# A change to a kernel

A Trainium2 kernel in Tile. Each change is traced through the code before it is run; then its result is given, and at the end why.

## The inputs

From the reference program:

~~~python
D_MODEL = 1024
BATCH = 1
SEQ = 128
DEPTH = 2
DEC_BATCH = 1
DEC_SEQ = 256
PAST_LEN = 128
GRID_W = 64
MLA_HEADS = 6
MLA_NOPE = 64
MLA_ROPE = 32
MLA_QK = MLA_NOPE + MLA_ROPE
MLA_V = 64
Q_LORA = 256
KV_LORA = 128
NA_HEADS = 6
NA_HD = 64
NA_KR = 8
NA_KW = 16
DF_HEADS = 4
DF_HD = 64
DF_QK = 32
MLA_W = MLA_HEADS * MLA_V
NA_W = NA_HEADS * NA_HD
DF_W = DF_HEADS * DF_HD
MIX_W = MLA_W + NA_W + DF_W
SPLIT_SIZES = (Q_LORA, KV_LORA, MLA_ROPE, NA_W, NA_W, NA_W, DF_W, DF_W, DF_W)
IN_COLS = Q_LORA + KV_LORA + MLA_ROPE + 3 * NA_W + 3 * DF_W
D_FF = -(-8 * D_MODEL // (3 * 256)) * 256
ROPE_BASE = 10000.0
EPS = 1e-6
Q_BLOCK = 128
NEG = -1e30
kernel_name = 'hybrid_mla_natten_diff_dit_step'
~~~

The reference program's inputs, by name, type and shape:

~~~text
x_prompt: float32 [1, 128, 1024]
x_sample: float32 [1, 256, 1024]
cache_mla_ckv: float32 [1, 2, 128, 128]
cache_mla_krope: float32 [1, 2, 128, 32]
cache_na_k: float32 [1, 2, 6, 128, 64]
cache_na_v: float32 [1, 2, 6, 128, 64]
cache_df_k: float32 [1, 2, 4, 128, 64]
cache_df_v: float32 [1, 2, 4, 128, 64]
c: float32 [1, 1024]
c_ctx: float32 [1024]
w_mod: float32 [2, 1024, 6144]
b_mod: float32 [2, 6144]
g_mix: float32 [2, 1024]
w_in: float32 [2, 1024, 2336]
g_qa: float32 [2, 256]
w_uq: float32 [2, 256, 576]
g_kva: float32 [2, 128]
w_ukv: float32 [2, 128, 768]
g_mla_q: float32 [2, 96]
g_mla_k: float32 [2, 96]
g_na_q: float32 [2, 64]
g_na_k: float32 [2, 64]
na_rpb: float32 [2, 6, 15, 31]
g_df_q: float32 [2, 32]
g_df_k: float32 [2, 32]
df_lq1: float32 [2, 32]
df_lk1: float32 [2, 32]
df_lq2: float32 [2, 32]
df_lk2: float32 [2, 32]
g_df_sub: float32 [2, 64]
w_out: float32 [2, 1024, 1024]
g_ffn: float32 [2, 1024]
w_gate: float32 [2, 1024, 2816]
w_up: float32 [2, 1024, 2816]
w_down: float32 [2, 2816, 1024]
~~~

## The kernel

This version passes the check below. Parts that the changes do not touch are left out, as marked.

~~~python
import math
from contextlib import ExitStack
import numpy as np
import concourse.bass as bass
import concourse.tile as tile
from concourse import mybir
from concourse._compat import with_exitstack
F32 = mybir.dt.float32
F32R = mybir.dt.float32r
AF = mybir.ActivationFunctionType
ALU = mybir.AluOpType
AX = mybir.AxisListType
P = 128
DM = 1024
KD = DM // P
NT = 384
NL = 256
# ... lines 18 to 23 left out
GRID_W = 64
CHUNKS = ((0, 416), (416, 384), (800, 384), (1184, 384), (1568, 512), (2080, 256))
PC_BMOD, PC_GMIX, PC_GFFN, PC_GQA, PC_GKVA, PC_NAQ, PC_NAK, PC_SUB, PC_MQ, PC_MK, PC_W = (
    0, 48, 56, 64, 66, 67, 68, 69, 70, 71, 72)
PR_MQ, PR_MK, PR_NAK, PR_DQ, PR_DK, PR_KVA, PR_L, PR_W = 0, 96, 192, 256, 288, 320, 448, 576
CA_CKV, CA_KR, CA_NAK, CA_NAV, CA_DFK, CA_DFV, CA_W = 0, 128, 160, 544, 928, 1184, 1440
KEY0 = {"P": 0, 0: 128, 1: 256, 2: 384}
@with_exitstack
def trunk(ctx: ExitStack, tc, xT_d, cv_d, pcol_d, prow_d, cache_d, dfk_d, rope_d, bias_d, ident_d,
          w_mod, w_in, w_uq, w_ukv, w_out, w_gate, w_up, w_down, yT_d, new_d):
    nc = tc.nc
    PSUM = bass.MemoryType.PSUM
    cst = ctx.enter_context(tc.tile_pool(name="cst", bufs=1))
    act = ctx.enter_context(tc.tile_pool(name="act", bufs=1))
    par = ctx.enter_context(tc.tile_pool(name="par", bufs=1))
    raw = ctx.enter_context(tc.tile_pool(name="raw", bufs=3))
    wsp = ctx.enter_context(tc.tile_pool(name="wsp", bufs=3))
    sm = ctx.enter_context(tc.tile_pool(name="sm", bufs=4))
    ps_m = ctx.enter_context(tc.tile_pool(name="ps_m", bufs=1, space=PSUM))
    cnt = [0]
    def nm(s):
        cnt[0] += 1
        return f"{s}_{cnt[0]}"
    def bank(pool, tag):
        return pool.tile([P, 512], F32, tag=tag, name=nm(tag))
    pools = {}
    def phase(name, **tags):
        if "es" in pools:
            pools["es"].close()
            pools.clear()
        pools["es"] = e = ExitStack()
        for t, n in tags.items():
            pools[t] = e.enter_context(tc.tile_pool(name=f"ps_{name}_{t}", bufs=n, space=PSUM))
    def acc(tag="a"):
        return bank(pools[tag], tag)
    def small(n):
        return sm.tile([P, 16], F32, tag="small", name=nm("small"), bufs=32)[:, :n]
    def tps():
        return bank(pools["t"], "t")
# ... lines 63 to 74 left out
    ident = cst.tile([P, P], F32, name="ident")
# ... lines 76 to 80 left out
    def load(src, shape):
        r = raw.tile([P, 2048], F32, tag="raw", name=nm("raw"))
        n = 1
        for s in shape:
            n *= s
        v = r[:, :n]
        if len(shape) == 2:
            v = v.rearrange("p (a b) -> p a b", a=shape[0])
        nc.sync.dma_start(v, src)
        return v
    def split(src, shape):
        a, b = shape
        hi = wsp.tile([P, 1024], F32R, tag="wh", name=nm("wh"))[:, :a * b].rearrange("p (a b) -> p a b", a=a)
        lo = wsp.tile([P, 1024], F32R, tag="wl", name=nm("wl"))[:, :a * b].rearrange("p (a b) -> p a b", a=a)
        nc.scalar.activation(hi, src, AF.Copy)
        nc.vector.tensor_tensor(lo, src, hi.bitcast(F32), op=ALU.subtract)
        return hi, lo
    w_order, w_ready, w_next = [], {}, [0]
    raws = {}
    def w_raw(key, src, shape):
        if key not in raws:
            raws[key] = load(src, shape)
# ... lines 103 to 113 stand in the diff
                        for sub, ww in ((0, w),) if w is not None else ((0, w_gate), (1, w_up)):
                            w_order.append(((name, l, mb + m, sub), (name, l, mb, sub),
                                            ww[l, :, mb * P:(mb + 2) * P].rearrange("(k p) c -> p k c", p=P), [KD, 256],
                                            slice(0, KD), slice(m * P, (m + 1) * P), (KD, P)))
            for m in range(KD):
                for kb in range(0, KF, 11):
# ... lines 120 to 123 left out
    def w_get(*key, ahead=2):
        want = next(i for i, o in enumerate(w_order) if o[0] == key)
        while w_next[0] <= min(want + ahead, len(w_order) - 1):
            k, rk, src, rs, ks, cs, shape = w_order[w_next[0]]
            r = w_raw(rk, src, rs)
            w_ready[k] = split(r[:, ks, cs], shape)
            w_next[0] += 1
        return w_ready.pop(key)
    def mm3(out, sh, sl, mh, ml, first, last):
        nc.tensor.matmul(out, sh, mh, start=first, stop=False)
        nc.tensor.matmul(out, sh, ml, start=False, stop=False)
        nc.tensor.matmul(out, sl, mh, start=False, stop=last)
    mods = [cst.tile([P, 48, 2], F32, name=f"mod{l}") for l in range(DEPTH)]
    aff = [cst.tile([P, 2, KD, 2], F32, name=f"aff{l}") for l in range(DEPTH)]
# ... lines 138 to 149 stand in the diff
                for i in range(2):
                    nc.sync.dma_start(t[:, i], w_mod[l, kb * P:(kb + 2) * P, cols[2 * i]:cols[2 * i] + 512].rearrange("(k p) c -> p k c", p=P))
                ws = [[t[:, g // 2, k, (g % 2) * n:(g % 2) * n + n] for g in range(4)] for k in range(2)]
            for k in range(kn):
                for g in range(4):
                    nc.tensor.matmul(pm[32 * g:32 * g + 32, :n], sv[:, kb + k, :], ws[k][g],
                                     start=(kb + k == 0), stop=(kb + k == KD - 1), tile_position=(0, 32 * g))
            yield
        ev = sm.tile([P, 512], F32, tag="mev", name=nm("mev"), bufs=1)
        nc.scalar.activation(ev[:, :n], pm[:, :n], AF.Copy)
        nb = n // P
        pt = tps().rearrange("p (b r) -> p b r", r=P)
        for b in range(nb):
            nc.tensor.transpose(pt[:, b, :], ev[:, b * P:(b + 1) * P], ident)
        for g in range(4):
            c0 = cols[g] // P
            nc.vector.tensor_tensor(
# ... lines 167 to 174 stand in the diff
    def mod_steps(n):
        while n > 0 and mod_q:
            try:
                next(mod_q[0])
                n -= 1
# ... lines 180 to 187 stand in the diff
            aff[l][:, i, k0:k1], mods[l][:, c0 + k0:c0 + k1, :], 1.0,
            pcol[l][:, g0 + k0:g0 + k1].unsqueeze(2).to_broadcast([P, k1 - k0, 2]), op0=ALU.add, op1=ALU.mult)
    STREAMS = ((0, NL, 0), (NL, NT, 1))
    def norm_add(st, k):
        sq = sm.tile([P, NT], F32, tag="row", name=nm("sq"), bufs=6)
        nc.scalar.activation(sq, xT[:, k, :], AF.Square)
        if k == 0:
            st["acc"] = sq
        elif k < KD - 1:
# ... lines 197 to 209 stand in the diff
        nc.gpsimd.tensor_tensor(rs, ms, mhalf[:, :3], op=ALU.pow)
# ... lines 211 to 219 stand in the diff
            nc.vector.tensor_tensor(t, xT[:, k, :], bc, op=ALU.mult)
            for a, b, v in STREAMS:
                nc.vector.tensor_scalar(t[:, a:b], t[:, a:b], aff[l][:, 0, k, v:v + 1],
                                        mods[l][:, k, v:v + 1], op0=ALU.mult, op1=ALU.add)
            nc.scalar.activation(hh[:, k, :], t, AF.Copy)
            nc.vector.tensor_tensor(hl[:, k, :], t, hh[:, k, :].bitcast(F32), op=ALU.subtract)
# ... lines 226 to 240 left out
    def bc3(ap, n):
        return ap.unsqueeze(2).to_broadcast([P, ap.shape[1], n])
    def bcm(ap, n):
        return ap.unsqueeze(1).to_broadcast([P, n, ap.shape[1]])
# ... lines 245 to 251 left out
        nc.vector.tensor_tensor(out, out, tmp, op=ALU.add)
    w_plan()
    for l in range(DEPTH):
        pc = pcol[l]
        phase(f"in{l}", z=4, u=2, t=1)
        if l == 0:
            nst = {}
# ... lines 259 to 275 stand in the diff
        wk = es.enter_context(tc.tile_pool(name=f"wk{l}", bufs=2))
        def tok(n=576, dt=F32):
            return wk.tile([P, 576], dt, tag="tok", name=nm("tok"), bufs=6)[:, :n]
        def heads(ap, h):
            return ap.rearrange("p (h d) -> p h d", h=h)
# ... lines 281 to 295 stand in the diff
            g = prow[:, off:off + 32]
            nc.vector.tensor_tensor(tb[:, :, 0, :], rope[:, :, 0, :], bcm(g, 2), op=ALU.mult)
            t5, r5 = (v[:, :, 1, :].rearrange("p t (h s e) -> p t h s e", h=2, s=2) for v in (tb, rope))
            g4 = g.rearrange("p (h s e) -> p h s e", h=2, s=2)
            for s in range(2):
                nc.vector.tensor_tensor(t5[:, :, :, s, :], r5[:, :, :, s, :],
# ... lines 302 to 304 left out
        lp = sm.tile([P, 2, 32], F32, tag="lp", name=nm("lp"), bufs=1)
        lq = prow[:, PR_L:PR_L + 128].rearrange("p (a b c) -> p a b c", a=2, b=2)
        nc.vector.tensor_tensor(lp, lq[:, :, 0, :], lq[:, :, 1, :], op=ALU.mult)
        ls = small(2)
        nc.vector.tensor_reduce(ls, lp, axis=AX.X, op=ALU.add)
        le = small(2)
# ... lines 311 to 316 stand in the diff
        def pump(n):
# ... lines 318 to 327 stand in the diff
                    for k in range(2):
                        mm3(z[t][:, :n], hh[:, kb + k, s], hl[:, kb + k, s], wh[:, k, :], wl[:, k, :],
# ... lines 330 to 336 stand in the diff
        mskr = ws.tile([P, 4], F32, name=f"mskr{l}")
        nc.vector.tensor_copy(ckT[:, 0:P], cache[:, CA_CKV:CA_CKV + P])
        mla = [units(3, 96) for _ in range(2)]
        vm = ws.tile([P, 4, 6, 64], F32, name=f"vm{l}")
        def key_rope(i, src, tab):
            junk = wk.tile([P, 8, 32], F32, tag="rt", name=nm("rt"), bufs=3)
# ... lines 343 to 350 left out
        def done_a(t, z):
            ms = small(2)
            junk = tok()
            nc.scalar.activation(junk[:, 0:256], z[:, 0:256], AF.Square, scale=1.0 / 16, accum_out=ms[:, 0:1])
            nc.scalar.activation(junk[:, 256:384], z[:, 256:384], AF.Square, scale=128.0 ** -0.5, accum_out=ms[:, 1:2])
            rs = small(2)
# ... lines 357 to 367 left out
            def transposes():
                pt = tps()
                for j in range(3):
                    nc.tensor.transpose(pt[:, j * P:(j + 1) * P], n[:, j * P:(j + 1) * P], ident)
                for j in range(2):
                    nc.scalar.activation(cqT[:, j, t * P:(t + 1) * P], pt[:, j * P:(j + 1) * P], AF.Copy,
                                         scale=pc[:, PC_GQA + j:PC_GQA + j + 1])
                nc.scalar.activation(ckT[:, KEY0[t]:KEY0[t] + P], pt[:, 256:384], AF.Copy, scale=pc[:, PC_GKVA:PC_GKVA + 1])
            todo.append(transposes)
        def heads_T(which, n, c0, col):
            def half(j):
                pt = tps()[:96, :NT].rearrange("p (h t) -> p h t", h=3)
# ... lines 380 to 387 stand in the diff
            ms = small(6)
            for c in range(2):
                zq = acc("u")
                for k in range(2):
                    nc.tensor.matmul(zq[:, :288], cqT[:, k, s], wuq[:, k, c * 288:(c + 1) * 288], start=(k == 0), stop=(k == 1))
                junk = tok()
                nc.scalar.activation(junk[:, :288], zq[:, :288], AF.Square)
                nc.vector.tensor_reduce(ms[:, 3 * c:3 * c + 3], heads(junk[:, :288], 3), axis=AX.X, op=ALU.add)
                zz.append(zq)
# ... lines 397 to 412 stand in the diff
            zz = []
            ms = small(6)
            for c in range(2):
                zk = acc("u")
                nc.tensor.matmul(zk[:, :384], ckT[:, k0:k0 + P], wukv[:, c * 384:(c + 1) * 384], start=True, stop=True)
                zv = heads(zk[:, :384], 3)
                jv = heads(tok(192), 3)
                nc.scalar.activation(jv, zv[:, :, 0:64], AF.Square, scale=96.0 ** -0.5)
                nc.vector.tensor_reduce(ms[:, 3 * c:3 * c + 3], jv, axis=AX.X, op=ALU.add)
                nc.scalar.activation(vm[:, i, 3 * c:3 * c + 3, :], zv[:, :, 64:128], AF.Copy)
                zz.append(zv)
            rs = small(6)
            rsqrt(rs, ms, mskr[:, i:i + 1])
            n = heads(tok(), 6)
            for c in range(2):
# ... lines 428 to 440 stand in the diff
                nc.scalar.activation(junk, z[:, :384], AF.Square, scale=1.0 if which == 0 else 0.125)
                ms = small(6)
                nc.vector.tensor_reduce(ms, heads(junk, 6), axis=AX.X, op=ALU.add)
                rs = small(6)
                rsqrt(rs, ms, 64 * EPS if which == 0 else EPS)
                n = tok(384)
                nc.vector.tensor_tensor(heads(n, 6), heads(z[:, :384], 6), bc3(rs, 64), op=ALU.mult)
                if which == 1 and t == 2:
                    nk = tok(384)
                    nc.gpsimd.tensor_tensor(heads(nk, 6), heads(n, 6), bcm(prow[:, PR_NAK:PR_NAK + 64], 6), op=ALU.mult)
                    nc.gpsimd.dma_start(new_d[l, :, CA_NAK:CA_NAK + 384], nk)
                def transposes():
                    pt = tps()[:, :NT].rearrange("p (h t) -> p h t", h=3)
                    for j in range(3):
                        nc.tensor.transpose(pt[:, j, :], n[:, j * P:(j + 1) * P], ident)
                    if which == 0:
# ... lines 457 to 466 stand in the diff
                nc.gpsimd.dma_start(new_d[l, :, CA_NAV:CA_NAV + 384], vn[:, 3].rearrange("p h d -> p (h d)"))
        g1(3, done_nv, 2)
        dfo = []
        def done_d(t, z):
            if not dfo:
                pump(len(todo))
                dfo.append(ws.tile([P, 3, 16, 32], F32, tag="m2", name=nm("dfo")))
            junk = tok(512)
# ... lines 475 to 478 left out
            rs = small(16)
# ... lines 480 to 483 left out
            for i, (tb, off) in enumerate((("dq", PR_DQ), ("dk", PR_DK))):
                hs = slice(8 * i, 8 * i + 8)
                if t < 2:
                    tmp = wk.tile([P, 8, 32], F32, tag="rt", name=nm("rt"), bufs=3)
                    rot_into(dfo[0][:, t, hs, :], n[:, hs, :], 8, tabs[tb][:, t], tmp)
                else:
# ... lines 490 to 503 stand in the diff
        ol = act.tile([P, KD, NT], F32R, tag="hl", name=nm("ol"))
# ... lines 505 to 527 stand in the diff
            st = {}
            def lat(i, t):
                def s1():
                    if i == 0 and t == 0:
                        st["pT"] = [wk.tile([P, 3, NL], F32, tag="pT", name=nm("pT"), bufs=4) for _ in range(2)]
                        if biased:
                            st["bias"] = wk.tile([P, 2, 6, 64], F32, tag="bias", name=nm("bias"))
                            nc.sync.dma_start(st["bias"], bias_d[l, :, h0:h0 + 2])
                    ps = acc("s")[:, :NT]
                    nc.tensor.matmul(ps, qs[i][:, t * P:(t + 1) * P], ks[i][:, 0:NT], start=True, stop=True)
                    if biased:
# ... lines 539 to 547 stand in the diff
                return s1, s2, None
            def own():
                def s1():
                    maps = []
                    for i in range(2):
                        if biased or i == 0:
# ... lines 554 to 562 stand in the diff
                def s3():
                    po = acc("o")
                    for b in range(3):
                        for i in range(2):
                            nc.tensor.matmul(po[64 * i:64 * i + 64, 0:NL], v[:, b, h0 + i, :], st["pT"][i][:, b, :],
                                             start=(b == 0), stop=(b == 2), tile_position=(0, 64 * i))
# ... lines 569 to 579 left out
        def df_unit(h):
            qd, kd = dfu[h] = units(2, P, F32R)
# ... lines 582 to 584 left out
            nc.scalar.activation(kd[:, :, 0:P], kc, AF.Copy)
            nc.vector.tensor_tensor(kd[64:, :, 0:P], kc[64:], kd[64:, :, 0:P].bitcast(F32), op=ALU.subtract)
            def tile_T(t):
                src = dfo[0][:, t].rearrange("p (i a) d -> p i a d", i=2)[:, :, 2 * h:2 * h + 2, :]
                sts = []
                for i in range(2):
# ... lines 591 to 597 stand in the diff
                def second():
                    pt = tps().rearrange("p (i a t) -> p i a t", i=2, a=2)
                    for i in range(2):
                        for a in range(2):
                            w = sts[i][:, a, 1 - i:5 - i, :].rearrange("p s d -> p (s d)")
                            nc.tensor.matmul(pt[:, i, a, :], w, identr, start=True, stop=True)
# ... lines 604 to 613 left out
        def df_steps(h):
            st = {}
            def part(t):
                nk = NT if t < 2 else P
                nb = nk // P
                def s1():
                    qd, kd = dfu[h]
                    while ready[h]:
                        pump(1)
# ... lines 623 to 645 stand in the diff
                def s3():
# ... lines 647 to 656 stand in the diff
                    rsqrt(rs, ms, EPS)
                    if h % 2 == 0:
# ... lines 659 to 665 stand in the diff
                            kt = 6 + h // 2
                            nc.scalar.activation(oh[:, kt, :], pt, AF.Copy, scale=subg)
                            nc.vector.scalar_tensor_tensor(ol[:, kt, :], pt, subg, oh[:, kt, :].bitcast(F32),
                                                           op0=ALU.mult, op1=ALU.subtract)
                        todo.append(last)
# ... lines 671 to 673 left out
        def mla_pair(j):
            hs = [2 * j, 2 * j + 1]
# ... lines 676 to 679 left out
        at = {}
        for j in range(2):
            mla_pair(j)
        at[len(steps)] = 0
        mla_pair(2)
        at[len(steps)] = 1
        na_pair(0)
        df_steps(0)
        at[len(steps)] = 2
        na_pair(1)
        df_steps(1)
        at[len(steps)] = 3
# ... lines 692 to 698 stand in the diff
                df_unit(at[i])
            if i < len(steps):
                steps[i][0]()
            if 2 <= i < len(steps) + 2:
                steps[i - 2][1]()
# ... lines 704 to 727 stand in the diff
        sh2 = mods[l][:, 24:32, :]
        nc.scalar.activation(fh[:, :, NT:], sh2, AF.Copy)
        nc.vector.tensor_tensor(fl[:, :, NT:], sh2, fh[:, :, NT:].bitcast(F32), op=ALU.subtract)
# ... lines 731 to 736 stand in the diff
                wh, wl = w_get("gu", l, m, sub)
                po = acc()
# ... lines 739 to 761 stand in the diff
            for kb in (0, 6, 11, 17):
                wh, wl = w_get("down", l, m, kb)
                for k in range(6 if kb in (0, 11) else 5):
                    mm3(po[:, :NT], wh[:, k, :], wl[:, k, :], uh[:, kb + k, :], ul[:, kb + k, :],
                        kb + k == 0, kb + k == KF - 1)
# ... lines 767 to 780 stand in the diff
def _bias_index():
    p = np.arange(P)
    half, cq = p // GRID_W, p % GRID_W
    u = np.arange(6)
    ck = np.arange(GRID_W)
# ... lines 786 to 800 left out
def kernel(**inputs):
# ... lines 802 to 814 left out
    prow = np.concatenate([a["g_mla_q"], a["g_mla_k"], a["g_na_k"], a["g_df_q"], a["g_df_k"], a["g_kva"],
# ... lines 816 to 820 left out
    cache = np.concatenate([a["cache_mla_ckv"][0].transpose(0, 2, 1), a["cache_mla_krope"][0],
# ... lines 822 to 825 left out
    bias = rpb[:, :, _bias_index()].transpose(0, 2, 1, 3, 4)
# ... lines 827 to 838 left out
    for n, v in feeds.items():
        v = np.ascontiguousarray(v)
        arrays[f"in_{n}"] = v
        args.append(nc.dram_tensor(f"in_{n}", v.shape, mybir.dt.from_np(v.dtype), kind="ExternalInput").ap())
    for n, s in outs.items():
        args.append(nc.dram_tensor(f"out_{n}", s, F32, kind="ExternalOutput").ap())
# ... lines 845 to 856 left out
~~~

## The check

Each version is built for the chip and then run in the instruction-level simulator with its race detector on. The run must end, and the outputs must be finite and agree with the reference within bounds. A version can fail by a data race, a semaphore race, a deadlock, NaN or inf, wrong values, a read of memory that it has not written, or a refusal by the build. The simulator fills memory that was never written with NaN and refuses most reads of bytes that still belong to an earlier tile. Tile gives a tile its slot at its first write; tiles of one tag take their slots in the order in which the code first writes them, while other ready work may be reordered; a deadlock over slots is found when the kernel is built. The race detector takes semaphore waits and drains, with what follows from them, as order. Queue order serves between TensorE's matmuls and transposes, except in the row-tile case below; on another engine it does not order a compute instruction's write after an earlier compute instruction's read, whatever the distance. It also counts as data races, when nothing orders them, two engines on one PSUM bank and 32-partition quadrant, reads included; two matmuls from different row tiles of one tiling mode into one bank and quadrant; and two Pool instructions in which different Q7 cores both read or both write the same 16 partitions, the cores being counted from each operand's start partition. A wait on an engine's compute instruction covers its earlier compute instructions. Most reads of SBUF or PSUM bytes last written under another tensor's name are refused, padding included.

## Change 1, to the kernel above

~~~diff
--- before.py
+++ after.py
@@ -103,11 +103,13 @@
         return raws[key]
     def w_plan():
         for l in range(DEPTH):
-            for c0, n in CHUNKS:
-                for kb in range(0, KD, 2):
-                    w_order.append((("in", l, c0, kb), ("in", l, c0, kb // 4),
-                                    w_in[l, kb // 4 * 512:(kb // 4 + 1) * 512, c0:c0 + n].rearrange("(k p) c -> p k c", p=P), [4, n],
-                                    slice(kb % 4, kb % 4 + 2), slice(0, n), (2, n)))
+            blocks = [(c0, n, kb) for c0, n in CHUNKS for kb in range(0, KD, 2)]
+            if l == 0:
+                blocks[2:6] = blocks[4:6] + blocks[2:4]
+            for c0, n, kb in blocks:
+                w_order.append((("in", l, c0, kb), ("in", l, c0, kb // 4),
+                                w_in[l, kb // 4 * 512:(kb // 4 + 1) * 512, c0:c0 + n].rearrange("(k p) c -> p k c", p=P), [4, n],
+                                slice(kb % 4, kb % 4 + 2), slice(0, n), (2, n)))
             for name, w, nt in (("out", w_out, KD), ("gu", None, KF)):
                 for mb in range(0, nt, 2):
                     for m in range(2):
@@ -138,12 +140,12 @@
     pcol = [cst.tile([P, PC_W], F32, name=f"pcol{l}") for l in range(DEPTH)]
     for l in range(DEPTH):
         nc.gpsimd.dma_start(pcol[l], pcol_d[l])
-    def mod_set(l, cols, n):
+    def mod_set(l, cols, n, pre=()):
         pm = bank(ps_m, "m")
         kn = 512 // n
         for kb in range(0, KD, kn):
             if kn == 1:
-                w = load(w_mod[l, kb * P:(kb + 1) * P, cols[0]:cols[0] + 2048], [2048])
+                w = pre[kb] if kb < len(pre) else load(mod_rows(l, kb, cols[0]), [2048])
                 ws = [[w[:, g * n:(g + 1) * n] for g in range(4)]]
             else:
                 t = raw.tile([P, 2, 2, 512], F32, tag="raw", name=nm("raw"))
@@ -167,8 +169,10 @@
                 mods[l][:, c0:c0 + nb, :], pt[:, :nb, 32 * g:32 * g + 2],
                 pcol[l][:, PC_BMOD + c0:PC_BMOD + c0 + nb].unsqueeze(2).to_broadcast([P, nb, 2]), op=ALU.add)
     mod_q = []
-    def mod_full(l, q):
-        yield from mod_set(l, [q * 2048 + g * 512 for g in range(4)], 512)
+    def mod_rows(l, kb, c0):
+        return w_mod[l, kb * P:(kb + 1) * P, c0:c0 + 2048]
+    def mod_full(l, q, pre=()):
+        yield from mod_set(l, [q * 2048 + g * 512 for g in range(4)], 512, pre)
         if q != 1:
             mod_aff(l, q // 2, 0, KD)
         yield
@@ -180,8 +184,10 @@
             except StopIteration:
                 mod_q.pop(0)
     def mod_until(gen):
-        while gen in mod_q:
-            mod_steps(1)
+        if gen in mod_q:
+            for _ in gen:
+                pass
+            mod_q.remove(gen)
     def mod_aff(l, i, k0, k1):
         c0, g0 = (8, PC_GMIX) if i == 0 else (32, PC_GFFN)
         nc.vector.scalar_tensor_tensor(
@@ -197,13 +203,12 @@
             nc.vector.tensor_tensor(st["acc"], st["acc"], sq, op=ALU.add)
         else:
             st["last"] = sq
-    def norm_rstd(st, tag, fill=lambda n: None):
+    def norm_rstd(st, tag):
         pm = acc(tag)
         for i, sq in enumerate((st["acc"], st["last"])):
             for t in range(3):
                 nc.tensor.matmul(pm[:, t:t + 1], sq[:, t * P:(t + 1) * P], ones[:, 0:1],
                                  start=(i == 0 and t == 0), stop=(i == 1 and t == 2))
-            fill(1)
         ms = small(3)
         nc.vector.tensor_scalar(ms, pm[:, :3], 1.0 / DM, EPS, op0=ALU.mult, op1=ALU.add)
         rs = small(3)
@@ -211,9 +216,10 @@
         dg = sm.tile([P, 3, P], F32, tag="row", name=nm("dg"), bufs=6)
         for t in range(3):
             nc.vector.tensor_scalar(dg[:, t, :], ident, rs[:, t:t + 1], None, op0=ALU.mult)
+        yield
         bc = acc(tag)
         nc.tensor.matmul(bc[:, :NT], ones, dg, start=True, stop=True)
-        return bc[:, :NT]
+        yield bc[:, :NT]
     def norm_apply(l, bc, hh, hl, k0, k1):
         for k in range(k0, k1):
             t = sm.tile([P, NT], F32, tag="row", name=nm("nt"), bufs=6)
@@ -259,17 +265,29 @@
             for k in range(KD):
                 norm_add(nst, k)
             bc1s = sm.tile([P, NT], F32, tag="row", name="bc1s", bufs=6)
-            nc.scalar.activation(bc1s, norm_rstd(nst, "u"), AF.Copy)
+            nc.scalar.activation(bc1s, list(norm_rstd(nst, "u"))[1], AF.Copy)
             hh = act.tile([P, KD, NT], F32R, tag="hh", name=nm("hh"))
             hl = act.tile([P, KD, NT], F32R, tag="hl", name=nm("hl"))
+            z0 = {}
             for h in range(2):
                 for _ in mod_set(0, [h * 512, h * 512 + 256, 1024 + h * 512, 1024 + h * 512 + 256], 256):
                     pass
                 mod_aff(0, 0, 4 * h, 4 * h + 4)
                 norm_apply(0, bc1s, hh, hl, 4 * h, 4 * h + 4)
-            mod_gens = {}
+                if h == 0:
+                    for ci in range(2):
+                        c0, n = CHUNKS[ci]
+                        z0[ci] = [acc("z" if ci == 0 or t == 0 else "u") for t in range(3)]
+                        for kb in (0, 2):
+                            wh, wl = w_get("in", 0, c0, kb, ahead=1 if (ci, kb) < (1, 2) else 0)
+                            for t in range(3):
+                                for k in range(2):
+                                    s = slice(t * P, (t + 1) * P)
+                                    mm3(z0[ci][t][:, :n], hh[:, kb + k, s], hl[:, kb + k, s], wh[:, k, :], wl[:, k, :],
+                                        kb + k == 0, False)
+            mod_gens, early = {}, []
             for key in ((0, 1), (0, 2), (1, 0), (1, 1), (1, 2)):
-                mod_gens[key] = mod_full(*key)
+                mod_gens[key] = mod_full(*key, pre=early if key == (1, 1) else ())
                 mod_q.append(mod_gens[key])
         es = ExitStack()
         ws = es.enter_context(tc.tile_pool(name=f"ws{l}", bufs=1))
@@ -281,15 +299,16 @@
         def units(h, dims, dt=F32):
             return (ws.tile([P, 3, NT], dt, tag="qu", name=nm("qu"), bufs=3)[:dims, :h, :],
                     ws.tile([P, 3, 512], dt, tag="ku", name=nm("ku"), bufs=3)[:dims, :h, :])
+        dma = nc.sync if l == 0 else nc.gpsimd
         cache = ws.tile([P, 160], F32, name=f"cache{l}")
-        nc.gpsimd.dma_start(cache, cache_d[l, :, 0:160])
+        dma.dma_start(cache, cache_d[l, :, 0:160])
         prow = par.tile([P, PR_W], F32, tag="prow", name=nm("prow"))
         nc.gpsimd.dma_start(prow, prow_d[l:l + 1, :].to_broadcast([P, PR_W]))
         wuq = ws.tile([P, 2, 576], F32, tag="m1", name=nm("wuq"))
-        nc.gpsimd.dma_start(wuq, w_uq[l].rearrange("(k p) c -> p k c", p=P))
+        dma.dma_start(wuq, w_uq[l].rearrange("(k p) c -> p k c", p=P))
         m2 = ws.tile([P, 1536], F32, tag="m2", name=nm("m2"))
         wukv = m2[:, 768:]
-        nc.gpsimd.dma_start(wukv, w_ukv[l])
+        dma.dma_start(wukv, w_ukv[l])
         tabs = {}
         for name, off in (("mq", PR_MQ + 64), ("mk", PR_MK + 64), ("dq", PR_DQ), ("dk", PR_DK)):
             tb = par.tile([P, 2, 2, 32], F32, tag="tab" + name, name=nm("tab"))
@@ -311,6 +330,8 @@
         nc.scalar.activation(le, ls, AF.Exp)
         lam = par.tile([P, 1], F32, tag="lam", name=nm("lam"))
         nc.vector.tensor_scalar(lam, le[:, 0:1], le[:, 1:2], lam_init, op0=ALU.subtract, op1=ALU.add)
+        nlam = par.tile([P, 1], F32, tag="nlam", name=nm("nlam"))
+        nc.vector.tensor_scalar(nlam, lam, -1.0, None, op0=ALU.mult)
         subg = par.tile([P, 1], F32, tag="subg", name=nm("subg"))
         nc.vector.tensor_scalar(subg, pc[:, PC_SUB:PC_SUB + 1], 1.0 - lam_init, None, op0=ALU.mult)
         todo = []
@@ -318,10 +339,12 @@
             for _ in range(n):
                 if todo:
                     todo.pop(0)()
-        def g1(ci, done, n_pump):
+        slot = [0]
+        def g1(ci, done, every, most=100):
             c0, n = CHUNKS[ci]
-            z = [acc("z") for _ in range(3)]
-            for kb in range(0, KD, 2):
+            begun = l == 0 and ci < 2
+            z = z0[ci] if begun else [acc("z") for _ in range(3)]
+            for kb in range(4 if begun else 0, KD, 2):
                 wh, wl = w_get("in", l, c0, kb)
                 for t in range(3):
                     s = slice(t * P, (t + 1) * P)
@@ -330,7 +353,10 @@
                             kb + k == 0, kb + k == KD - 1)
                     if kb == KD - 2:
                         done(t, z[t])
-                pump(n_pump)
+                    slot[0] += 1
+                    if slot[0] % every == 0 and most:
+                        pump(1)
+                        most -= 1
         cqT = m2[:, :768].rearrange("p (k t) -> p k t", k=2)
         ckT = ws.tile([P, 512], F32, name=f"ckT{l}")
         krt = ws.tile([P, 4, 32], F32, name=f"krt{l}")
@@ -380,8 +406,7 @@
                 for h in range(3):
                     nc.tensor.transpose(pt[:, h, :], n[:, 3 * j + h, :], ident)
                 nc.scalar.activation(mla[j][which][:, :, c0:c0 + P], pt, AF.Copy, scale=col[:96, :])
-            todo.append(lambda: half(0))
-            todo.append(lambda: half(1))
+            todo[1:1] = [lambda: half(0), lambda: half(1)]
         def up_q(t):
             s = slice(t * P, (t + 1) * P)
             zz = []
@@ -397,16 +422,17 @@
             rs = small(6)
             rsqrt(rs, ms, 96 * EPS)
             n = heads(tok(), 6)
+            tail = n[:, :, 64:96]
+            tmp, tmp2 = (wk.tile([P, 8, 32], F32, tag="rt", name=nm("rt"), bufs=3)[:, :6, :] for _ in range(2))
             for c in range(2):
-                nc.vector.tensor_tensor(n[:, 3 * c:3 * c + 3, :], heads(zz[c][:, :288], 3), bc3(rs[:, 3 * c:3 * c + 3], 96), op=ALU.mult)
-            tail = n[:, :, 64:96]
+                hs = slice(3 * c, 3 * c + 3)
+                zv = heads(zz[c][:, :288], 3)
+                nc.vector.tensor_tensor(n[:, hs, 0:64], zv[:, :, 0:64], bc3(rs[:, hs], 64), op=ALU.mult)
+                nc.vector.tensor_tensor(tmp2[:, hs, :], zv[:, :, 64:96], bc3(rs[:, hs], 32), op=ALU.mult)
             if t < 2:
-                tmp = wk.tile([P, 8, 32], F32, tag="rt", name=nm("rt"), bufs=3)[:, :6, :]
-                tmp2 = wk.tile([P, 8, 32], F32, tag="rt", name=nm("rt"), bufs=3)[:, :6, :]
-                nc.gpsimd.tensor_copy(tmp2, tail)
                 rot_into(tail, tmp2, 6, tabs["mq"][:, t], tmp)
             else:
-                nc.vector.tensor_tensor(tail, tail, bcm(prow[:, PR_MQ + 64:PR_MQ + 96], 6), op=ALU.mult)
+                nc.vector.tensor_tensor(tail, tmp2, bcm(prow[:, PR_MQ + 64:PR_MQ + 96], 6), op=ALU.mult)
             heads_T(0, n, t * P, pc[:, PC_MQ:PC_MQ + 1])
         def up_kv(i):
             k0 = KEY0["P"] if i == 0 else KEY0[i - 1]
@@ -428,13 +454,13 @@
                 nc.vector.tensor_tensor(n[:, 3 * c:3 * c + 3, 0:64], zz[c][:, :, 0:64], bc3(rs[:, 3 * c:3 * c + 3], 64), op=ALU.mult)
             nc.vector.tensor_tensor(n[:, :, 64:96], bcm(krt[:, i, :], 6), bc3(rs, 32), op=ALU.mult)
             heads_T(1, n, k0, pc[:, PC_MK:PC_MK + 1])
-        g1(0, done_a, 0)
-        todo += [lambda: up_kv(0), lambda: up_q(0), lambda: up_kv(1), lambda: up_q(1), lambda: up_kv(2),
-                 lambda: up_q(2), lambda: up_kv(3)]
+        g1(0, done_a, 100)
+        for f, i in ((up_kv, 0), (up_q, 0), (up_kv, 1), (up_q, 1), (up_kv, 2), (up_q, 2), (up_kv, 3)):
+            todo += [lambda f=f, i=i: f(i), lambda: None]
         qTn, kTn = units(3, P)
         vn = ws.tile([P, 4, 6, 64], F32, name=f"vn{l}")
-        nc.gpsimd.dma_start(kTn[:, :, 0:P], cache_d[l, :, CA_NAK:CA_NAK + 384].rearrange("p (a b) -> p a b", a=3))
-        nc.gpsimd.dma_start(vn[:, 0].rearrange("p h d -> p (h d)"), cache_d[l, :, CA_NAV:CA_NAV + 384])
+        dma.dma_start(kTn[:, :, 0:P], cache_d[l, :, CA_NAK:CA_NAK + 384].rearrange("p (a b) -> p a b", a=3))
+        dma.dma_start(vn[:, 0].rearrange("p h d -> p (h d)"), cache_d[l, :, CA_NAV:CA_NAV + 384])
         def done_n(which):
             def done(t, z):
                 junk = tok(384)
@@ -457,10 +483,10 @@
                         nc.scalar.activation(qTn[:, :, t * P:(t + 1) * P], pt, AF.Copy, scale=pc[:, PC_NAQ:PC_NAQ + 1])
                     else:
                         nc.scalar.activation(kTn[:, :, KEY0[t]:KEY0[t] + P], pt, AF.Copy, scale=pc[:, PC_NAK:PC_NAK + 1])
-                todo.append(transposes)
+                todo.insert(min(t + 1, len(todo)), transposes)
             return done
-        g1(1, done_n(0), 1)
-        g1(2, done_n(1), 1)
+        g1(1, done_n(0), 1 if l == 0 else 2, 3 if l == 0 else 100)
+        g1(2, done_n(1), 2)
         def done_nv(t, z):
             nc.scalar.activation(vn[:, 1 + t].rearrange("p h d -> p (h d)"), z[:, :384], AF.Copy)
             if t == 2:
@@ -490,14 +516,14 @@
                     nc.vector.tensor_tensor(dfo[0][:, t, hs, :], n[:, hs, :], bcm(prow[:, off:off + 32], 8), op=ALU.mult)
             if t == 2:
                 nc.gpsimd.dma_start(new_d[l, :, CA_DFK:CA_DFK + 256], dfo[0][:, t, 8:16, :].rearrange("p h d -> p (h d)"))
-        g1(4, done_d, 2)
+        g1(4, done_d, 1)
         vd = ws.tile([P, 4, 4, 64], F32, tag="m1", name=nm("vd"))
         nc.gpsimd.dma_start(vd[:, 0].rearrange("p h d -> p (h d)"), cache_d[l, :, CA_DFV - 256:CA_DFV])
         def done_dv(t, z):
             nc.scalar.activation(vd[:, 1 + t].rearrange("p h d -> p (h d)"), z[:, :256], AF.Copy)
             if t == 2:
                 nc.gpsimd.dma_start(new_d[l, :, CA_DFV:CA_DFV + 256], vd[:, 3].rearrange("p h d -> p (h d)"))
-        g1(5, done_dv, 2)
+        g1(5, done_dv, 1)
         pump(len(todo))
         phase(f"at{l}", s=3, o=2, t=2)
         oh = act.tile([P, KD, NT], F32R, tag="hh", name=nm("oh"))
@@ -505,23 +531,25 @@
         def softmax(maps):
             n = sum(ps.shape[1] for ps in maps)
             nk = maps[0].shape[2]
-            mx = small(n)
-            e = wk.tile([P, NT], F32, tag="e", name=nm("e"), bufs=5)[:, :n * nk].rearrange("p (n k) -> p n k", n=n)
-            su = small(n)
-            i = 0
+            mx, su, r = small(n), small(n), small(n)
+            es_ = []
             for ps in maps:
+                i = len(es_)
                 nc.vector.tensor_reduce(mx[:, i:i + ps.shape[1]], ps, axis=AX.X, op=ALU.max, negate=True)
+                if nk == NT or i == 0:
+                    e = wk.tile([P, NT], F32, tag="e", name=nm("e"), bufs=5)
                 for j in range(ps.shape[1]):
-                    nc.scalar.activation(e[:, i, :], ps[:, j, :], AF.Exp, bias=mx[:, i:i + 1], accum_out=su[:, i:i + 1])
-                    i += 1
-            r = small(n)
+                    i = len(es_)
+                    es_.append(e if nk == NT else e[:, i * nk:(i + 1) * nk])
+                    nc.scalar.activation(es_[i], ps[:, j, :], AF.Exp, bias=mx[:, i:i + 1], accum_out=su[:, i:i + 1])
             nc.vector.reciprocal(r, su)
-            return e, r
+            return es_, su, r
         def blocks_T(e):
-            n = e.shape[1] // P
-            pt = tps()[:, :n * P].rearrange("p (b t) -> p b t", t=P)
-            for b in range(n):
-                nc.tensor.transpose(pt[:, b, :], e[:, b * P:(b + 1) * P], ident)
+            if not isinstance(e, list):
+                e = [e[:, b:b + P] for b in range(0, e.shape[1], P)]
+            pt = tps()[:, :len(e) * P].rearrange("p (b t) -> p b t", t=P)
+            for b, x in enumerate(e):
+                nc.tensor.transpose(pt[:, b, :], x, ident)
             return pt
         steps = []
         def pair_steps(kt, qs, ks, v, h0, biased):
@@ -539,9 +567,11 @@
                         u0 = 2 - 2 * t
                         nc.vector.tensor_tensor(ps[:, P:NT], ps[:, P:NT],
                                                 st["bias"][:, i, u0:u0 + 4, :].rearrange("p u c -> p (u c)"), op=ALU.add)
-                    e, r = softmax([ps.unsqueeze(1)])
-                    e = e[:, 0, :]
-                    nc.vector.tensor_scalar(e, e, r, None, op0=ALU.mult)
+                    (e,), _, r = softmax([ps.unsqueeze(1)])
+                    if t == 1:
+                        nc.gpsimd.tensor_tensor(e, e, r.to_broadcast([P, NT]), op=ALU.mult)
+                    else:
+                        nc.vector.tensor_scalar(e, e, r, None, op0=ALU.mult)
                     st[i, t] = e
                 def s2():
                     nc.scalar.activation(st["pT"][i][:, :, t * P:(t + 1) * P], blocks_T(st[i, t]), AF.Copy)
@@ -554,9 +584,9 @@
                             ps = acc("s")[:, :NL].rearrange("p (n k) -> p n k", n=2)
                             maps.append(ps[:, 0:1, :] if biased else ps)
                         nc.tensor.matmul(ps[:, 0 if biased else i, :], qs[i][:, NL:NT], ks[i][:, NT:512], start=True, stop=True)
-                    e, r = softmax(maps)
-                    nc.vector.tensor_tensor(e, e, bc3(r, P), op=ALU.mult)
-                    st["own"] = e.rearrange("p n k -> p (n k)")
+                    st["own"], _, r = softmax(maps)
+                    for i, e in enumerate(st["own"]):
+                        nc.vector.tensor_scalar(e, e, r[:, i:i + 1], None, op0=ALU.mult)
                 def s2():
                     st["pTc"] = wk.tile([P, 2, P], F32, tag="pTc", name=nm("pTc"))
                     nc.scalar.activation(st["pTc"], blocks_T(st["own"]), AF.Copy)
@@ -591,7 +621,7 @@
                     st = tok(320, F32R).rearrange("p (a s d) -> p a s d", a=2, s=5)
                     sb = src[:, i].unsqueeze(2).to_broadcast([P, 2, 2, 32])
                     nc.scalar.activation(st[:, :, 0:2, :], sb, AF.Copy)
-                    nc.vector.tensor_tensor(st[:, :, 2:4, :], sb, st[:, :, 0:2, :].bitcast(F32), op=ALU.subtract)
+                    nc.gpsimd.tensor_tensor(st[:, :, 2:4, :], sb, st[:, :, 0:2, :].bitcast(F32), op=ALU.subtract)
                     if i == 0:
                         nc.scalar.activation(st[:, :, 4, :], src[:, 0], AF.Copy)
                     sts.append(st)
@@ -623,23 +653,18 @@
                     if t == 0:
                         st["o"] = acc("o")[:, :192]
                     kr = slice(0, NT) if t < 2 else slice(NT, 512)
-                    ee = []
-                    if t < 2:
-                        for a in range(2):
-                            ps = acc("s")[:, :NT]
-                            nc.tensor.matmul(ps, qd[:, a, t * P:(t + 1) * P], kd[:, a, kr], start=True, stop=True)
-                            e, r = softmax([ps.unsqueeze(1)])
-                            ee.append((e[:, 0, :], r))
-                    else:
-                        ps = acc("s")[:, :NL].rearrange("p (n k) -> p n k", n=2)
-                        for a in range(2):
-                            nc.tensor.matmul(ps[:, a, :], qd[:, a, t * P:(t + 1) * P], kd[:, a, kr], start=True, stop=True)
-                        e, r = softmax([ps])
-                        ee = [(e[:, a, :], r[:, a:a + 1]) for a in range(2)]
-                    (e1, r1), (e2, r2) = ee
-                    nc.vector.tensor_scalar(e2, e2, r2, lam, op0=ALU.mult, op1=ALU.mult)
-                    nc.vector.scalar_tensor_tensor(e1, e1, r1, e2, op0=ALU.mult, op1=ALU.subtract)
+                    maps = []
+                    for a in range(2):
+                        if t < 2 or a == 0:
+                            ps = acc("s")[:, :NT if t < 2 else NL].rearrange("p (n k) -> p n k", k=nk)
+                            maps.append(ps)
+                        nc.tensor.matmul(ps[:, a if t == 2 else 0, :], qd[:, a, t * P:(t + 1) * P], kd[:, a, kr], start=True, stop=True)
+                    (e1, e2), su, r = softmax(maps)
+                    c = small(1)
+                    nc.vector.scalar_tensor_tensor(c, su[:, 0:1], nlam, r[:, 1:2], op0=ALU.mult, op1=ALU.mult)
+                    nc.vector.scalar_tensor_tensor(e1, e2, c, e1, op0=ALU.mult, op1=ALU.add)
                     st[t] = e1
+                    st["r", t] = r[:, 0:1]
                 def s2():
                     st["p", t] = wk.tile([P, 3, NL], F32, tag="pT", name=nm("pTd"), bufs=4)[:, :nb, :P]
                     nc.scalar.activation(st["p", t], blocks_T(st[t]), AF.Copy)
@@ -647,10 +672,13 @@
                     for b in range(nb):
                         nc.tensor.matmul(st["o"][:, t * 64:(t + 1) * 64], st["p", t][:, b, :], vd[:, b if t < 2 else 3, h, :],
                                          start=(b == 0), stop=(b == nb - 1))
+                    if t == 0:
+                        st["n"] = tok(192)
+                    nc.scalar.activation(st["n"][:, t * 64:(t + 1) * 64], st["o"][:, t * 64:(t + 1) * 64], AF.Copy, scale=st["r", t])
                     if t < 2:
                         return
                     junk = tok(192)
-                    nc.scalar.activation(junk, st["o"], AF.Square, scale=0.125)
+                    nc.scalar.activation(junk, st["n"], AF.Square, scale=0.125)
                     ms = small(3)
                     nc.vector.tensor_reduce(ms, heads(junk, 3), axis=AX.X, op=ALU.add)
                     rs = small(3)
@@ -659,7 +687,7 @@
                         outs[h // 2] = wk.tile([P, NT], F32, tag="e", name=nm("dn"), bufs=5)
                     n = outs[h // 2]
                     nc.vector.tensor_tensor(n.rearrange("p (t i d) -> p t i d", t=3, i=2)[:, :, h % 2, :],
-                                            heads(st["o"], 3), bc3(rs, 64), op=ALU.mult)
+                                            heads(st["n"], 3), bc3(rs, 64), op=ALU.mult)
                     if h % 2 == 1:
                         def last():
                             pt = blocks_T(n).rearrange("p b t -> p (b t)")
@@ -692,7 +720,15 @@
         na_pair(2)
         df_steps(2)
         df_steps(3)
-        n_mod = 27 if l == 0 else 12
+        n_mod = 18 if l == 0 else 15
+        head_start = {}
+        def out_part(m, po, k0, k1):
+            if m not in head_start:
+                head_start[m] = (po, w_get("out", l, m, 0, ahead=1))
+            po, (wh, wl) = head_start[m]
+            for k in range(k0, k1):
+                mm3(po[:, :NT], wh[:, k, :], wl[:, k, :], oh[:, k, :], ol[:, k, :], k == 0, k == KD - 1)
+            return po
         due = 0
         for i in range(len(steps) + 3):
             if i in at:
@@ -704,24 +740,27 @@
             pump(1)
             if 3 <= i and steps[i - 3][2]:
                 steps[i - 3][2]()
-            while due < n_mod * (i + 1) // len(steps):
+            while due < min(n_mod, n_mod * (i + 3) // len(steps)):
                 mod_steps(1)
                 due += 1
+            if i == len(steps) - 1:
+                mod_until(mod_gens[(l, 1)])
+                mod_until(mod_gens[(l, 2)])
+            if i == len(steps):
+                out_part(0, bank(ps_m, "m"), 0, 7)
+            if i == len(steps) + 1:
+                out_part(1, acc("o"), 0, 7)
         pump(len(todo))
-        mod_until(mod_gens[(l, 1)])
-        mod_until(mod_gens[(l, 2)])
         es.close()
-        phase(f"ff{l}", a=6, t=1)
         es = ExitStack()
         ff = es.enter_context(tc.tile_pool(name=f"ff{l}", bufs=1))
         fh = ff.tile([P, KD, NT + 2], F32R, name=f"fh{l}")
         fl = ff.tile([P, KD, NT + 2], F32R, name=f"fl{l}")
         nst = {}
         for m in range(KD):
-            wh, wl = w_get("out", l, m, 0)
-            po = acc()
-            for k in range(KD):
-                mm3(po[:, :NT], wh[:, k, :], wl[:, k, :], oh[:, k, :], ol[:, k, :], k == 0, k == KD - 1)
+            if m == 2:
+                phase(f"ff{l}", a=6, t=1)
+            po = out_part(m, None, 7, KD) if m < 2 else out_part(m, acc(), 0, KD)
             gated(l, m, po, 16)
             gain_split(l, m, fh, fl)
             norm_add(nst, m)
@@ -731,6 +770,7 @@
         rb = ff.tile([P, NT], F32, name=f"rb{l}")
         uh = ff.tile([P, KF, NT], F32R, name=f"uh{l}")
         ul = ff.tile([P, KF, NT], F32R, name=f"ul{l}")
+        waiting = []
         for m in range(KF):
             pos = []
             for sub in range(2):
@@ -739,23 +779,32 @@
                 for k in range(KD):
                     mm3(po[:, :NT + 2], wh[:, k, :], wl[:, k, :], fh[:, k, :], fl[:, k, :], k == 0, k == KD - 1)
                 pos.append(po)
+            waiting.append((m, pos))
             if m == 0:
-                nc.scalar.activation(rb, norm_rstd(nst, "a"), AF.Copy)
-            pp = []
-            for po in pos:
-                sc = small(2)
-                nc.vector.tensor_copy(sc, po[:, NT:NT + 2])
-                t = sm.tile([P, NT], F32, tag="row", name=nm("gt"), bufs=6)
-                nc.vector.tensor_tensor(t, po[:, :NT], rb, op=ALU.mult)
-                pp.append((t, sc))
-            (g, gs), (u, us) = pp
-            for a, b, v in STREAMS:
-                nc.scalar.activation(g[:, a:b], g[:, a:b], AF.Silu, bias=gs[:, v:v + 1])
-                nc.vector.scalar_tensor_tensor(u[:, a:b], u[:, a:b], us[:, v:v + 1], g[:, a:b], op0=ALU.add, op1=ALU.mult)
-            nc.scalar.activation(uh[:, m, :], u, AF.Copy)
-            nc.vector.tensor_tensor(ul[:, m, :], u, uh[:, m, :].bitcast(F32), op=ALU.subtract)
+                rstd = norm_rstd(nst, "a")
+                next(rstd)
+                continue
+            if m == 1:
+                nc.scalar.activation(rb, next(rstd), AF.Copy)
+            for mm, pos in waiting:
+                pp = []
+                for po in pos:
+                    sc = small(2)
+                    nc.vector.tensor_copy(sc, po[:, NT:NT + 2])
+                    t = sm.tile([P, NT], F32, tag="row", name=nm("gt"), bufs=6)
+                    nc.vector.tensor_tensor(t, po[:, :NT], rb, op=ALU.mult)
+                    pp.append((t, sc))
+                (g, gs), (u, us) = pp
+                for a, b, v in STREAMS:
+                    nc.scalar.activation(g[:, a:b], g[:, a:b], AF.Silu, bias=gs[:, v:v + 1])
+                    nc.vector.scalar_tensor_tensor(u[:, a:b], u[:, a:b], us[:, v:v + 1], g[:, a:b], op0=ALU.add, op1=ALU.mult)
+                nc.scalar.activation(uh[:, mm, :], u, AF.Copy)
+                nc.vector.tensor_tensor(ul[:, mm, :], u, uh[:, mm, :].bitcast(F32), op=ALU.subtract)
+            waiting = []
         if l + 1 < DEPTH:
-            mod_until(mod_gens[(l + 1, 0)])
+            for i in range(2):
+                early.append(act.tile([P, 2048], F32, tag=("hh", "hl")[i], name=nm("early")))
+                nc.gpsimd.dma_start(early[i], mod_rows(l + 1, i, 2048))
         nst = {}
         for m in range(KD):
             po = acc()
@@ -767,14 +816,20 @@
             gated(l, m, po, 40)
             if l + 1 < DEPTH:
                 norm_add(nst, m)
+                if m < 7:
+                    mod_steps(1 if m < 5 else 2)
             else:
                 nc.gpsimd.dma_start(yT_d[:, m, :], xT[:, m, :])
         if l + 1 < DEPTH:
+            assert mod_gens[(l + 1, 0)] not in mod_q[1:]
+            mod_steps(1)
+            rstd = norm_rstd(nst, "a")
+            next(rstd)
+            mod_steps(1)
+            bc = next(rstd)
+            mod_steps(1)
             hh = act.tile([P, KD, NT], F32R, tag="hh", name=nm("hh"))
             hl = act.tile([P, KD, NT], F32R, tag="hl", name=nm("hl"))
-            mod_steps(2)
-            bc = norm_rstd(nst, "a", mod_steps)
-            mod_steps(2)
             norm_apply(l + 1, bc, hh, hl, 0, KD)
         es.close()
     phase("end")
~~~

### Trace

1. Hunks in order.
   - `w_plan` permutes `blocks[2:6]` for l=0.
   - `mod_set`/`mod_full` take `pre`; `mod_until` drains a generator directly.
   - `norm_rstd` becomes a generator with two yields.
   - `z0` starts chunks 0 and 1 early (tags z, u).
   - Some loads move to `nc.sync`; `nlam` is new.
   - `g1` pumps by `slot`; `heads_T` and `done_n` insert into `todo`; None-like fillers are added.
   - `up_q` rewrites its tail through `tmp2`.
   - `softmax` returns lists; two elementwise ops go to gpsimd.
   - The df combine uses `c`, `st["r", t]` and `st["n"]` (tag tok).
   - `out_part` opens groups in ps_m and "o"; `phase(ff)` moves to m==2.
   - The gate loop defers m=0; `early` uses tags hh/hl; mod steps move into the down loop.

2. Weight order. The l=0 blocks become c0:0,2; c1:0,2; c0:4,6; c1:4,6. `z0` consumes the first four, and `g1` starts at kb=4 for ci 0 and 1, so keys match. With `ahead` 1,1,1,0, at most two wh tiles are pending, against 3 bufs. Each half-chunk raw is used only by its own two splits; c0 needs 4*416=1664 of 2048 columns. This closes.

3. `z0` banks. Chunk 0 takes three z, chunk 1 one z and two u: 4+2, plus t and ps_m, makes 8. The earlier u tiles of `norm_rstd` end at the `bc1s` copy. Could `up_kv` ask for u while chunk 1 holds both? `g1(0, done_a, 100)` makes slots 1..6 and never pumps; `g1(1, ..., 1, 3)` pumps three times at kb=4, exactly the three `done_a` transposes. The first `up_kv` comes after `done_n` has read the u banks. `z0` reads hh 0..3, written by the h=0 `norm_apply`, and the later start flag is false. No conflict.

4. `todo` and the m2 slot. m2 holds cqT and `wukv`; `dfo` reuses tag "m2" in a bufs=1 pool after `pump(len(todo))`. Is every `up_kv` emitted by then? For l=0, after the three transposes there are 14 entries, 14 halves and 6 `done_n` transposes, 34 in all. Pumps: slots 14..24 give 6, 26..36 give 6, 37..45 give 9: 21 done, 13 to go. The queue then is half, kv2, None, q2, None, kv3, None: 7. Popping 7 with insertion at index 1 runs half, kv2, None, half, half, q2, None and leaves half, half, kv3, None. So `up_kv(3)` reads `wukv` in code after `dfo` is first written. For l=1, 27 of 37 are done, the queue is 6 long, and kv3 again remains.

5. Is that a cycle? The first `dfo` write needs m2 released, hence the two `up_kv(3)` matmuls. Those need ckT (written long before) and two u banks, freed when q2 has read them; q2 stands before `dfo`. The matmuls write PSUM first, so no tok, small or rt slot precedes them, and nothing in them reads `dfo`. The only obstacle is code order, and other ready work may be reordered around a write that waits for a slot. On the printed rules there is no cycle, and the old bytes are read before the slot changes hands. A stricter scheduler would make this a deadlock; that risk remains.

6. tok, 6 bufs, l=0. At kv0 three `done_n` tiles are held, plus jv and n: at most 5. At `done_n(1)` t=2, K0, T2, K1, K2 with junk and nk reach 6, and junk ends early. For l=1 the same walk stays at 6 or below. In attention `st["n"]` lives from t=0 to t=2 beside the `sts` pairs; the queuing of `second` is left out. If three pairs were held at once, the matmuls of `second` need only its pair, `identr` and a t bank, so they can run and free them.

7. `up_q`. n columns 0:64 and `tmp2` are written for both halves; `rot_into` or the multiply writes 64:96 before the transposes. At t=2 `tmp` is simply unused. All columns are covered.

8. `softmax`. For nk=384 each map gets its own e; for nk=128 one e serves both slices. df t<2 uses two s banks of 3; e peaks at two held, two new and one `dn`: 5. `c = su1*(-lam)*r2`, then e1 + c*e2, scaled by r1 at `st["n"]`, equals the old difference. Columns t*64 are filled for t=0,1,2 before Square. Values agree. The groups in bank "o" follow one another, and each start clears bits, not data, as the Trainium skill's PSUM page states.

9. gpsimd operands. e, r, st and src are all SBUF, starting at partition 0, so each core touches its own 16 partitions. The GPSIMD ban on PSUM is not met, since `lat` multiplies after Exp has moved data to e. The F32R output keeps the former access pattern; the Trainium skill does not say whether producer engine matters.

10. `out_part`. Attention modulation ends after 18 steps (9 per generator), and 15 for l=1 since 3 of (1,1) ran earlier; so ps_m is free at i=len. Does `oh[:, 0:7]` exist by then? With a the index after `df_steps(1)`, len=a+11; kt=6's `last` is appended at a+2 behind a few queued items, done near a+6. na2's own s3 runs at a+7. The second "o" bank is free after df2's s3 at len-1, and df3 holds one: 2 of 2. wh holds out0, out1, out2: 3 of 3, with out0 and out1 released before m=2 asks for more. Both banks are read by `gated` before `phase(ff)` at m==2. Fine.

11. Gate loop. Tag a: two po, pm, two po, bc equals 6. Both m=0 and m=1 are handled at m=1 after `rb`. The row tiles `acc`, `last`, `dg` end before four `gt` tiles matter.

12. Down loop. m<7 gives 5+2*2=9 steps, completing (1,0) including `mod_aff`; it sits at mod_q[0], so the assert holds. Then (1,1) uses early[0], early[1], load(kb=2), columns from 2048, matching `mod_rows(l + 1, i, 2048)`. Each early is 8192 bytes in a 12288-byte slot, after oh/ol's last reads; the new hh/hl come after its reads.

13. Forecast: no fault is certain. The riskiest access is `up_kv(3)` reading `wukv` after `dfo` claims m2; it closes because `nc.tensor.matmul(zk[:, :384], ckT[:, k0:k0 + P], wukv[...]` needs nothing that waits on `dfo`. A slot deadlock is the chief alternative; a pass is expected.

Verdict before the run: it passes the check (chance of passing: 66 in 100).

### Result

The version passed the check.

## Why change 1 passed

A near version deadlocked:

~~~text
DeadlockException: Deadlock detected!
Tile early_1013_4698 (needed by I-4699, InstDMACopy from kernel.py::805) is waiting for a slot of tag 'hh' of pool 'act' (bufs=1); all of that tag's slots are held by oh_304_1451.
Tile early_1014_4700 (needed by I-4701, InstDMACopy from kernel.py::805) is waiting for a slot of tag 'hl' of pool 'act' (bufs=1); all of that tag's slots are held by ol_305_1452.
Tile m_722_2690 (needed by I-2691, InstMatmult from kernel.py::135) is waiting for a slot of tag 'm' of pool 'ps_m' (bufs=1); all of that tag's slots are held by m_716_2666.
[cut]
~~~

From that version to this one:

~~~diff
--- before.py
+++ after.py
@@ -185,6 +185,8 @@
                 mod_q.pop(0)
     def mod_until(gen):
-        while gen in mod_q:
-            mod_steps(1)
+        if gen in mod_q:
+            for _ in gen:
+                pass
+            mod_q.remove(gen)
     def mod_aff(l, i, k0, k1):
         c0, g0 = (8, PC_GMIX) if i == 0 else (32, PC_GFFN)
@@ -339,5 +341,5 @@
                     todo.pop(0)()
         slot = [0]
-        def g1(ci, done, every):
+        def g1(ci, done, every, most=100):
             c0, n = CHUNKS[ci]
             begun = l == 0 and ci < 2
@@ -353,6 +355,7 @@
                         done(t, z[t])
                     slot[0] += 1
-                    if slot[0] % every == 0:
+                    if slot[0] % every == 0 and most:
                         pump(1)
+                        most -= 1
         cqT = m2[:, :768].rearrange("p (k t) -> p k t", k=2)
         ckT = ws.tile([P, 512], F32, name=f"ckT{l}")
@@ -404,6 +407,5 @@
                     nc.tensor.transpose(pt[:, h, :], n[:, 3 * j + h, :], ident)
                 nc.scalar.activation(mla[j][which][:, :, c0:c0 + P], pt, AF.Copy, scale=col[:96, :])
-            todo.append(lambda: half(0))
-            todo.append(lambda: half(1))
+            todo[1:1] = [lambda: half(0), lambda: half(1)]
         def up_q(t):
             s = slice(t * P, (t + 1) * P)
@@ -482,7 +484,7 @@
                     else:
                         nc.scalar.activation(kTn[:, :, KEY0[t]:KEY0[t] + P], pt, AF.Copy, scale=pc[:, PC_NAK:PC_NAK + 1])
-                todo.append(transposes)
+                todo.insert(min(t + 1, len(todo)), transposes)
             return done
-        g1(1, done_n(0), 2)
+        g1(1, done_n(0), 1 if l == 0 else 2, 3 if l == 0 else 100)
         g1(2, done_n(1), 2)
         def done_nv(t, z):
@@ -739,5 +741,5 @@
             if 3 <= i and steps[i - 3][2]:
                 steps[i - 3][2]()
-            while due < n_mod * (i + 3) // len(steps):
+            while due < min(n_mod, n_mod * (i + 3) // len(steps)):
                 mod_steps(1)
                 due += 1
~~~

The fragile place is the single "m" slot of `ps_m`, shared by modulation sets and `out_part(0, bank(ps_m, "m"), 0, 7)`. A set begun before `out_part` but finished later would hold it. Two edits prevent this; the code decides it.

- `mod_until` drains one generator and removes it. The old `mod_steps(1)` loop, meeting an exhausted generator still queued, popped it on `StopIteration` and then stepped the next one, since `n` was still 1. After 18 steps (0, 2) is in that state, so (1, 0) began at `i == len(steps) - 1`.
- `min(n_mod, ...)` caps the schedule. Taking 42 steps (six pairs of five, four df units of three; some of those lines are left out), the uncapped 18 * 45 // 42 gives 19 at `i == len(steps)`, one more step just before `out_part`.

The message fits: `m_722_2690`, needed by matmul I-2691, waits for "m" held by `m_716_2666`, likely (1, 0)'s `pm` against `out_part`'s first matmul. The rest of that set comes later in the code: by the same count one step at `i == len(steps) + 2` (18 * 47 // 42 = 20), the others in the down loop. `oh_304_1451` and `ol_305_1452` stay held because `out_part` cannot read them, so both `early` tiles wait too. The list is cut. Each edit alone as a sufficient trigger: not run.

On a chip. No chip run of this version is shown, and a pass in the simulator leaves that open.

The trace in hindsight. The forecast was right. Step 10 decided it: 18 steps, 9 for each of two sets, leave `ps_m` free at `i == len(steps)`. It took that count on trust, testing neither the old overshoot in `mod_until` nor the cap, so it passed over the riskiest line and named `wukv` instead. Recounted: the `todo` walk of step 4 does leave `[half, half, kv3, None]` for l=0, and for l=1 `kv3` also remains; 5 + 2*2 = 9 down-loop steps hold. The result settles step 5's doubt: `up_kv(3)` after the `dfo` write in code order does not deadlock. Steps 6 and 10 rest partly on left-out lines.

To carry over. When a queue of generators shares a one-slot PSUM tag with other work, count the steps actually taken at each call, including the step that follows a `StopIteration` and any schedule that runs past its total, and check that no set is half done when the other user asks for the slot.
